# A change to a kernel

A Trainium2 kernel in Tile. Each change is traced through the code before it is run; then its result is given, and at the end why.

## The inputs

From the reference program:

~~~python
D_MODEL = 1024
BATCH = 1
SEQ = 1024
DEPTH = 1
EPS = 1e-6
CONV_WIDTH = 4
N_BRANCHES = 3
GMLP_WIDTH = D_MODEL
GMLP_GROUPS = 8
GMLP_GROUP_DIM = GMLP_WIDTH // GMLP_GROUPS
GMLP_CHUNK = 128
LRU_WIDTH = D_MODEL
LRU_HEADS = 8
LRU_HEAD_DIM = LRU_WIDTH // LRU_HEADS
LRU_C = 8.0
SSD_WIDTH = D_MODEL
SSD_HEAD_DIM = 64
SSD_HEADS = SSD_WIDTH // SSD_HEAD_DIM
SSD_GROUPS = 4
SSD_HEADS_PER_GROUP = SSD_HEADS // SSD_GROUPS
SSD_STATE = 128
SSD_CHUNK = 128
SSD_CONV_DIM = SSD_WIDTH + 2 * SSD_GROUPS * SSD_STATE
MLP_HIDDEN = 4 * D_MODEL
GMLP_IN = 2 * GMLP_WIDTH
LRU_IN = 2 * LRU_WIDTH
SSD_IN = SSD_WIDTH + SSD_CONV_DIM + SSD_HEADS
GATE_IN = N_BRANCHES * D_MODEL
D_IN = GMLP_IN + LRU_IN + SSD_IN + GATE_IN
SPLIT_POINTS = (GMLP_IN,
                GMLP_IN + LRU_IN,
                GMLP_IN + LRU_IN + SSD_WIDTH,
                GMLP_IN + LRU_IN + SSD_WIDTH + SSD_CONV_DIM,
                GMLP_IN + LRU_IN + SSD_IN)
~~~

The reference program's inputs, by name, type and shape:

~~~text
x: float32 [1, 1024, 1024]
norm_mix_g: float32 [1, 1024]
w_in: float32 [1, 1024, 10256]
b_gate: float32 [1, 3, 1024]
gmlp_ln_g: float32 [1, 1024]
gmlp_ln_b: float32 [1, 1024]
gmlp_w_s: float32 [1, 8, 128, 128]
gmlp_b_s: float32 [1, 8, 128]
lru_conv_w: float32 [1, 4, 1024]
lru_conv_b: float32 [1, 1024]
lru_w_r: float32 [1, 8, 128, 128]
lru_b_r: float32 [1, 1024]
lru_w_i: float32 [1, 8, 128, 128]
lru_b_i: float32 [1, 1024]
lru_lambda: float32 [1, 1024]
ssd_conv_w: float32 [1, 4, 2048]
ssd_conv_b: float32 [1, 2048]
ssd_dt_bias: float32 [1, 16]
ssd_a_log: float32 [1, 16]
ssd_d: float32 [1, 16]
ssd_norm_g: float32 [1, 1024]
w_branch_a: float32 [1, 1024, 1024]
w_branch_b: float32 [1, 1024, 1024]
w_branch_c: float32 [1, 1024, 1024]
w_out: float32 [1, 1024, 1024]
norm_mlp_g: float32 [1, 1024]
w_mlp_up: float32 [1, 1024, 4096]
w_mlp_down: float32 [1, 4096, 1024]
final_norm_g: float32 [1024]
~~~

## The kernel

This version passes the check below. Parts that the changes do not touch are left out, as marked.

~~~python
from contextlib import ExitStack
import concourse.bass as bass
import concourse.tile as tile
from concourse import mybir
from concourse._compat import with_exitstack
from concourse.masks import make_identity
F32 = mybir.dt.float32
F32R = mybir.dt.float32r
I32 = mybir.dt.int32
AF = mybir.ActivationFunctionType
ALU = mybir.AluOpType
ENG = mybir.EngineType
IN_ORDER = {ENG.PE, ENG.Activation}
P = 128
T = 1024
D = 1024
KD = D // P
# ... lines 18 to 28 left out
def trunk_kernel(ctx: ExitStack, tc: tile.TileContext, x, norm_mix_g, w_in, b_gate, gmlp_ln_g, gmlp_ln_b,
                 gmlp_w_s, gmlp_b_s, lru_conv_w, lru_conv_b, lru_w_r, lru_b_r, lru_w_i, lru_b_i, lru_lambda,
# ... lines 31 to 38 left out
    rawp = ctx.enter_context(tc.tile_pool(name="raw", bufs=2))
    small = ctx.enter_context(tc.tile_pool(name="small", bufs=1))
    auxp = ctx.enter_context(tc.tile_pool(name="auxps", bufs=4, space=bass.MemoryType.PSUM))
# ... lines 42 to 51 left out
    lrup = vectors.enter_context(tc.tile_pool(name="lruw", bufs=1))
# ... lines 53 to 57 left out
    def act(shape=(P, T), dt=F32):
        return pools[0].tile(list(shape), dt, tag="act", name=nm("a"))
    def half_(shape=(P, HF), dt=F32):
        return halfp.tile(list(shape), dt, tag="half", name=nm("h"))
    def aux():
        return auxp.tile([P, HF], F32, tag="aux", name=nm("aux"))
# ... lines 64 to 75 left out
        raw = pool.tile([P, 2, HF], F32, tag="raw", name=nm("raw")) if pool else act((P, 2, HF))
# ... lines 77 to 123 left out
    def transpose_rows(row):
        ps = [rowsp.tile([P, HF], F32, tag="rps", name=nm("rps")) for _ in range(2)]
        for k in range(KD):
# ... lines 127 to 139 left out
    def v_weights(bi, k2s=range(4), eng=None, cast=None):
# ... lines 141 to 143 left out
        for k2 in k2s:
# ... lines 145 to 149 left out
            else:
                for k in range(2):
                    hi, lo = half_(dt=F32R), half_(dt=F32R)
                    split(hi[:, :nt], lo[:, :nt], raw[:, k, :nt], eng, cast)
                    out_.append((hi[:, :nt], lo[:, :nt]))
        return out_
    X = Pairs(lambda shape, dt_: xp.tile(list(shape), dt_, tag="xn", name=nm("xn")))
# ... lines 157 to 162 left out
        ps = aux()
# ... lines 164 to 201 left out
    def v_matmuls(bi, wk, c, ps, ks):
        c0, n, has_dt = VBLOCKS[bi]
        nt = n + (16 if has_dt else 0)
        for k in ks:
            for i, (a, w) in enumerate(((0, 0), (0, 1), (1, 0))):
                mm(ps[:, :nt], X.tok(a, k, c), wk[k][w], start=(k == 0 and i == 0), stop=(k == KD - 1 and i == 2))
    def v_chunk(bi, wk, c):
        c0, n, has_dt = VBLOCKS[bi]
        nt = n + (16 if has_dt else 0)
        ps = aux()
        v_matmuls(bi, wk, c, ps, range(KD))
# ... lines 213 to 220 left out
        ps, sq = v_ps[c], act()[:, :n]
# ... lines 222 to 228 left out
    with tc.manual_schedule():
        rows, v_ps, xt = [], [None] * NCH, [None] * NCH
        def row_load(c):
            rows.append(act())
# ... lines 233 to 252 left out
        g2c = base.tile([P, 2 * KD], F32, name="g2c")
# ... lines 254 to 266 left out
        def v_start(c, ks):
            if ks[0] == 0:
                v_ps[c] = aux()
            v_matmuls(0, wv0, c, v_ps[c], ks)
        ps, gps = aux(), aux()
# ... lines 272 to 360 left out
    ts(out=vh, in0=va, scalar1=0.5, scalar2=None, op0=ALU.mult)
    scw = const.tile([P, 64], F32, name="scw")
    ts(out=scw, in0=vb, scalar1=0.5, scalar2=None, op0=ALU.mult)
    nlam = const.tile([P, 8], F32, name="nlam")
    ts(out=nlam, in0=va[:, LAM:LAM + 8], scalar1=-1.0, scalar2=None, op0=ALU.mult)
    spl = const.tile([P, 8], F32, name="spl")
    softplus(spl, nlam)
    s1 = const.tile([P, 8], F32, name="s1")
    ts(out=s1, in0=spl, scalar1=-2.0, scalar2=None, op0=ALU.mult)
    s2 = const.tile([P, 8], F32, name="s2")
    ts(out=s2, in0=spl, scalar1=-4.0, scalar2=None, op0=ALU.mult)
    def position_weights():
        wps = [aux() for _ in range(2)]
        for i in range(8):
            nc.tensor.transpose(out=wps[i // 4][:, i % 4 * P:(i % 4 + 1) * P], in_=wT[:, i, :], identity=ident)
        wsum, one_r = [act((P, 2, HF), F32R) for _ in range(2)], act(dt=F32R)[:, :P]
        actv(one_r, ones, AF.Copy)
        for q in range(2):
            split(wsum[q][:, 0], wsum[q][:, 1], wps[q])
            actv(wT[:, q * 4:q * 4 + 4, :], wps[q].rearrange("p (c n) -> p c n", c=4), AF.Copy)
        yield
        for q in range(2):
            ps = aux()
            for i in range(2):
                mm(ps, one_r, wsum[q][:, i], start=(i == 0), stop=(i == 1))
            for i in range(4):
                g = q * 4 + i
                stt(out=bs[:, g, :], in0=ps[:, i * P:(i + 1) * P], scalar=vh[:, LNB + g:LNB + g + 1], in1=bs[:, g, :], op0=ALU.mult, op1=ALU.add)
    wv2 = v_weights(2)
    positions = position_weights()
    for c in range(NCH):
        v_chunk(1, wv1, c)
        if c in (2, 5):
            next(positions, None)
    sub = ALU.subtract
    def w4(shape=(P, T), dt=F32):
        return wp.tile(list(shape), dt, tag="w", name=nm("wt"))
    def r4(shape=(P, T), dt=F32):
        return rawp.tile(list(shape), dt, tag="raw", name=nm("rt"))
    def seventh(ps, lhs, rhs, new):
        n = 0
        for kk in range(4):
            for l, r in ((0, 0), (0, 1), (1, 0)):
                mm(ps, lhs[l][kk], rhs[r][kk], start=(new and n == 0), stop=(n == 11), skip_group_check=not new)
                n += 1
    class Weights:
        def __init__(self, src, col, new):
            self.new = new
            self.a, self.b = r4((P, KD, P)), act((P, KD, P))
            for t, c0 in ((self.a, col), (self.b, col + P)):
                nc.sync.dma_start(out=t, in_=src[:, c0:c0 + P].rearrange("(k p) e -> p k e", p=P))
            self.op = {}
        def both(self, names, t):
            hi, lo = self.new((P, KD, P), F32R), self.new((P, KD, P), F32R)
            split(hi, lo, t)
            for i, n in enumerate(names):
                self.op[n] = [[p[:, 4 * i + kk, :] for kk in range(4)] for p in (hi, lo)]
        def cast1(self):
            self.both(("A11", "A12"), self.a)
        def sums1(self):
            self.s12, self.s34 = act((P, KD, P)), act((P, KD, P))
            tt(out=self.s12[:, 0:4], in0=self.b[:, 0:4], in1=self.b[:, 4:8], op=ALU.add)
            tt(out=self.s34[:, 0:4], in0=self.a[:, 0:4], in1=self.b[:, 0:4], op=sub)
        def sums2(self):
            tt(out=self.s12[:, 4:8], in0=self.s12[:, 0:4], in1=self.a[:, 0:4], op=sub)
            tt(out=self.s34[:, 4:8], in0=self.a[:, 4:8], in1=self.s12[:, 4:8], op=sub)
        def cast12(self):
            self.both(("S1", "S2"), self.s12)
        def cast34(self):
            self.both(("S3", "S4"), self.s34)
        def cast22(self):
            t = act((P, KD, P), F32R)
            split(t[:, 0:4], t[:, 4:8], self.b[:, 4:8])
            self.op["A22"] = [[t[:, 4 * p + kk, :] for kk in range(4)] for p in range(2)]
    def wtile(src):
        raw = rawp.tile([P, KD, P], F32, tag="raw", name=nm("raw"))
        nc.sync.dma_start(out=raw, in_=src.rearrange("(k p) e -> p k e", p=P))
        hi = wp.tile([P, KD, P], F32R, tag="w", name=nm("wh"))
        lo = wp.tile([P, KD, P], F32R, tag="w", name=nm("wl"))
        actv(hi, raw, AF.Copy)
        actv(lo, hi.bitcast(F32), AF.Copy, scale=-1.0)
        nc.gpsimd.dma_start(out=lo, in_=raw, accum_op=ALU.add)
        return hi, lo
    queue, ready, pending = [], [], []
    def unit(src, a, post):
        queue.append((src, a, post))
    def later(gen):
        pending.append(gen)
    def step():
        for g_ in list(pending):
            try:
                next(g_)
            except StopIteration:
                pending.remove(g_)
    def ahead(n):
        while len(ready) < min(n, len(queue)):
            ready.append(wtile(queue[len(ready)][0]))
    def product(ps, w, a, halves=(0, 1)):
        n = 0
        for k in range(KD):
            for wi, ai in ((0, 0), (0, 1), (1, 0)):
                for h in halves:
                    mm(ps[:, hsl(h)], w[wi][:, k, :], a.rhs(ai, k, h), start=(n == 0), stop=(n == 3 * KD - 1))
                n += 1
    def one_unit():
        ahead(AHEAD + 1)
        src, a, post = queue.pop(0)
        w = ready.pop(0)
        ps = mainp.tile([P, T], F32, tag="ps", name=nm("ps"))
        product(ps, w, a)
        post(ps)
        step()
    def run():
        while queue:
            one_unit()
    def unit_in(col, post):
        unit(w_in[:, col:col + P], X, post)
    def conv(dst, ps, taps, bias):
        actv(dst, ps, AF.Identity, scale=taps[3], bias=bias)
        for j in (1, 2, 3):
            stt(out=dst[:, j:], in0=ps[:, :T - j], scalar=taps[3 - j], in1=dst[:, j:], op0=ALU.mult, op1=ALU.add)
    yd = {b: dram.tile([KD, P, T], F32, name=f"y{b}_d") for b in "abc"}
    gd = [dram.tile([KD, P, T], F32, name=f"g{b}_d") for b in range(3)]
    yr_d = dram.tile([KD, P, T], F32, name="yr_d")
    hr_d = dram.tile([KD, P, T], F32, name="hr_d")
    dt = const.tile([P, NCH, 16], F32, name="dt")
    na = const.tile([P, 16], F32, name="na")
    adt = const.tile([P, NCH, 16], F32, name="adt")
    etot = const.tile([P, P], F32, name="etot")
    w2 = const.tile([P, NCH, 16], F32, name="w2")
    acs_d = dram.tile([2, P, P], F32, name="acs_d")
    acs_v = acs_d.rearrange("t (c h) l -> t c h l", h=16)
    def dt_stages():
        softplus(dt.rearrange("p c h -> p (c h)"), dtr.rearrange("p c h -> p (c h)"))
        tc.keep_in_program_order(actv(na, al, AF.Exp))
        ts(out=adt, in0=dt, scalar1=-1.0, scalar2=None, op0=ALU.mult)
        tt(out=adt, in0=adt, in1=na.unsqueeze(1).to_broadcast([P, NCH, 16]), op=ALU.mult)
        yield
        adt_f = adt.rearrange("p c h -> p (c h)")
        ps_a = aux()
        mm(ps_a[:, :P], tri, adt_f, start=True, stop=True)
        mm(ps_a[:, P:2 * P], ones, adt_f, start=True, stop=True)
        nc.vector.tensor_copy(out=acs, in_=ps_a[:, :P])
        actv(etot, ps_a[:, P:2 * P], AF.Exp)
        w2f = w2.rearrange("p c h -> p (c h)")
        tt(out=w2f, in0=ps_a[:, P:2 * P], in1=acs, op=ALU.subtract)
        actv(w2f, w2f, AF.Exp)
        tt(out=w2f, in0=w2f, in1=dt.rearrange("p c h -> p (c h)"), op=ALU.mult)
        yield
        ps_t = aux()
        nc.tensor.transpose(out=ps_t[:, :P], in_=acs, identity=ident)
        acsT = act((P, 2, P))
        nc.vector.tensor_copy(out=acsT[:, 0, :], in_=ps_t[:, :P])
        actv(acsT[:, 1, :], ps_t[:, :P], AF.Exp)
        nc.gpsimd.dma_start(out=acs_d.rearrange("t r l -> r t l"), in_=acsT)
        yield
    decays = dt_stages()
    next(decays)
    later(decays)
    def ssd_units(g):
        S = {}
        def xbc(key, ct):
            def post(ps):
                c = act()
                conv(c, ps, [scw[:, j * 16 + ct:j * 16 + ct + 1] for j in range(4)], vh[:, SCB + ct:SCB + ct + 1])
                t = act()
                actv(t, c, AF.Tanh)
                stt(out=c, in0=t, scalar=1.0, in1=c, op0=ALU.add, op1=ALU.mult)
                S[key] = c
                if key == "x1":
                    later(ssd_stages(g, S))
            unit_in(C_XBC + ct * P, post)
        xbc("b", 8 + g)
        xbc("c", 12 + g)
        xbc("x0", 2 * g)
        xbc("x1", 2 * g + 1)
    def ssd_stages(g, S):
        Bf, Cf, Xf = S["b"], S["c"], (S["x0"], S["x1"])
        hs = slice(4 * g, 4 * g + 4)
        Bt = act((P, NCH, P))
        xdt, xw, E, cb, pv, er = {}, {}, {}, {}, {}, {}
        def tok(c):
            return slice(c * P, (c + 1) * P)
        def chunks_into(q):
            return min(2, NCH - 1 - 2 * q)
        def rows_in(half):
            for q in (2 * half, 2 * half + 1):
                e = E[q] = act((P, 2, 4, P))
                for cc in range(2):
                    nc.gpsimd.dma_start(out=e[:, cc], in_=acs_v[0, 2 * q + cc, hs, :].partition_broadcast(P))
        def s1_(half):
            for j in range(2):
                t = er[half, j] = half_((P, 4, P))
                for h in range(2):
                    c0 = 4 * half + (half == 0)
                    nc.gpsimd.dma_start(out=t[64 * h:64 * h + 64, c0 - 4 * half:], in_=acs_v[1, c0:half * 4 + 4, 4 * g + 2 * j + h, :].partition_broadcast(64))
            for q in (2 * half, 2 * half + 1):
                ps = aux()
                for cc in range(2):
                    for j in range(2):
                        o = cc * 256 + j * P
                        nc.tensor.transpose(out=ps[:, o:o + P], in_=Xf[j][:, tok(2 * q + cc)], identity=ident)
                ev = ps.rearrange("p (c h d) -> p c h d", c=2, h=4)
                xdt[q], xw[q] = half_((P, 2, 4, 64)), half_((P, 2, 4, 64))
                tt(out=xdt[q], in0=ev, in1=dt[:, 2 * q:2 * q + 2, hs].unsqueeze(3).to_broadcast([P, 2, 4, 64]), op=ALU.mult)
                n = chunks_into(q)
                tt(out=xw[q][:, :n], in0=ev[:, :n], in1=w2[:, 2 * q:2 * q + n, hs].unsqueeze(3).to_broadcast([P, n, 4, 64]), op=ALU.mult)
            ps = aux()
            nt = 4 - half
            for i in range(nt):
                nc.tensor.transpose(out=ps[:, tok(i)], in_=Bf[:, tok(half * 4 + i)], identity=ident)
            actv(Bt[:, half * 4:half * 4 + nt, :], ps[:, :nt * P].rearrange("p (c n) -> p c n", c=nt), AF.Copy)
            cb[half] = aux()
            for i in range(4):
                c = half * 4 + i
                mm(cb[half][:, tok(i)], Bf[:, tok(c)], Cf[:, tok(c)], start=True, stop=True)
            cbm = half_((P, 4, P))
            tt(out=cbm, in0=cb[half].rearrange("p (c l) -> p c l", c=4), in1=tri.unsqueeze(1).to_broadcast([P, 4, P]), op=ALU.mult)
            for q in (2 * half, 2 * half + 1):
                e = E[q]
                for cc in range(2):
                    for h in range(4):
                        col = (2 * q + cc) * 16 + 4 * g + h
                        actv(e[:, cc, h, :], e[:, cc, h, :], AF.Relu, scale=-1.0, bias=acs[:, col:col + 1])
                actv(e, e, AF.Exp, scale=-1.0)
                for cc in range(2):
                    i = (2 * q + cc) % 4
                    tt(out=e[:, cc], in0=e[:, cc], in1=cbm[:, i].unsqueeze(1).to_broadcast([P, 4, P]), op=ALU.mult)
        def s2_(half):
            for q in (2 * half, 2 * half + 1):
                if q == 0:
                    pv[0] = half_((P, 2, 256))
                st = aux()
                for cc in range(chunks_into(q)):
                    mm(st[:, cc * 256:cc * 256 + 256], Bt[:, 2 * q + cc, :], xw[q][:, cc].rearrange("p h d -> p (h d)"), start=True, stop=True)
                for cc in range(chunks_into(q)):
                    c = 2 * q + cc
                    if cc == 1:
                        pv[q + 1] = half_((P, 2, 256))
                    dst = pv[(c + 1) // 2][:, (c + 1) % 2, :]
                    if c == 0:
                        nc.vector.tensor_copy(out=dst, in_=st[:, :256])
                        continue
                    for h in range(4):
                        col = c * 16 + 4 * g + h
                        o = slice(h * 64, h * 64 + 64)
                        stt(out=dst[:, o], in0=pv[q][:, cc, o], scalar=etot[:, col:col + 1],
                            in1=st[:, cc * 256 + h * 64:cc * 256 + h * 64 + 64], op0=ALU.mult, op1=ALU.add)
        def s3_(half):
            c0 = P * (half == 0)
            for j in range(2):
                yo, yi = aux(), aux()
                for i in range(c0 // P, 4):
                    c = half * 4 + i
                    mm(yo[:, tok(i)], pv[c // 2][:, c % 2, j * P:(j + 1) * P], Cf[:, tok(c)], start=True, stop=True)
                for i in range(4):
                    c = half * 4 + i
                    for h in range(2):
                        mm(yi[64 * h:64 * h + 64, tok(i)], xdt[c // 2][:, c % 2, 2 * j + h, :], E[c // 2][:, c % 2, 2 * j + h, :], start=True, stop=True)
                y, x_ = er[half, j].rearrange("p c l -> p (c l)"), Xf[j][:, hsl(half)]
                d = dcol[:, 2 * g + j:2 * g + j + 1]
                tt(out=y[:, c0:], in0=yo[:, c0:], in1=y[:, c0:], op=ALU.mult)
                tt(out=y[:, c0:], in0=yi[:, c0:], in1=y[:, c0:], op=ALU.add)
                if c0:
                    stt(out=y[:, :c0], in0=x_[:, :c0], scalar=d, in1=yi[:, :c0], op0=ALU.mult, op1=ALU.add)
                stt(out=y[:, c0:], in0=x_[:, c0:], scalar=d, in1=y[:, c0:], op0=ALU.mult, op1=ALU.add)
                nc.gpsimd.dma_start(out=yr_d[2 * g + j][:, hsl(half)], in_=y)
        rows_in(0)
        yield
        if g:
# ... lines 631 to 640 stand in the diff
        s2_(1)
        yield
        s3_(1)
    PLAIN = 6
    def lru_units(h):
        S = {}
        def post_x(ps):
# ... lines 648 to 655 stand in the diff
            for half in range(2):
                p_ = half_(dt=F32R), half_(dt=F32R)
                split(p_[0], p_[1], xb[:, hsl(half)])
                S["xs"].append(p_)
            if h < PLAIN:
                later(stages(False))
            else:
                v_group(h - PLAIN)
        def post_g(ps):
            S["g2"] = act()
            gelu2(S["g2"], ps, T)
            later(stages(True))
            if h == 7:
                later(mix(0))
        def stages(gated):
            if not gated:
                yield
            xb, w = S["xb"], S["w"]
            y = act()
            for half in range(2):
                tk = hsl(half)
                tri_ = []
                for q in range(2):
                    ps = aux()
                    for n, (wi, ai) in enumerate(((0, 0), (0, 1), (1, 0))):
                        mm(ps, w[wi][:, q * P:(q + 1) * P], S["xs"][half][ai], start=(n == 0), stop=(n == 2))
                    t = half_()
                    o = (LBR, LBI)[q] + h
                    actv(t, ps, AF.Tanh, scale=0.5, bias=vh[:, o:o + 1])
                    tri_.append(t)
                tr, ti = tri_
                m = half_()
                actv(m, tr, AF.Exp, scale=s2[:, h:h + 1], bias=s2[:, h:h + 1])
                actv(tr, tr, AF.Tanh, scale=s1[:, h:h + 1], bias=s1[:, h:h + 1])
                stt(out=m, in0=m, scalar=1.0, in1=tr, op0=ALU.add, op1=ALU.mult)
                stt(out=tr, in0=m, scalar=2.0, in1=m, op0=ALU.add, op1=ALU.mult)
                actv(m, m, AF.Identity, bias=1.0)
                actv(tr, tr, AF.Sqrt, scale=-1.0 / 16)
                stt(out=ti, in0=ti, scalar=1.0, in1=xb[:, tk], op0=ALU.add, op1=ALU.mult)
                tt(out=ti, in0=ti, in1=tr, op=ALU.mult)
                nc.vector.tensor_tensor_scan(out=y[:, tk], data0=m, data1=ti, initial=(0.0 if half == 0 else y[:, HF - 1:HF]),
                                             op0=ALU.mult, op1=ALU.add)
            if gated:
                tt(out=S["g2"], in0=y, in1=S["g2"], op=ALU.mult)
                nc.gpsimd.dma_start(out=yd["b"][h], in_=S["g2"])
            else:
                nc.gpsimd.dma_start(out=hr_d[h], in_=y)
        unit_in(C_XB + h * P, post_x)
        if h >= PLAIN:
            unit_in(C_GATE + h * P, post_g)
    v_of = {}
    def v_group(g):
        if g < 8:
            v_of[g] = act((P, NCH, P))
            nc.gpsimd.dma_start(out=v_of[g], in_=vn_d[:, g * P:(g + 1) * P].rearrange("(c p) d -> p c d", p=P))
    ya = {}
    def mix(g):
        vg = v_of.pop(g)
        y = ya[g] = act()
        for half in range(2):
            ps = aux()
            for i in range(4):
                mm(ps[:, i * P:(i + 1) * P], vg[:, half * 4 + i, :], wT[:, g, :], start=True, stop=True)
            stt(out=y[:, hsl(half)].rearrange("p (c t) -> p c t", t=P), in0=ps.rearrange("p (c t) -> p c t", t=P),
                scalar=vh[:, LNG + g:LNG + g + 1], in1=bs[:, g, :].unsqueeze(1).to_broadcast([P, 4, P]), op0=ALU.mult, op1=ALU.add)
        yield
    def gmlp_unit(g):
        def post(ps):
            u2, y = act(), ya.pop(g)
            gelu2(u2, ps, T)
            tt(out=y, in0=y, in1=u2, op=ALU.mult)
            nc.gpsimd.dma_start(out=yd["a"][g], in_=y)
            if g + 1 < 8:
                later(mix(g + 1))
            v_group(g + 2)
            if g == 0:
                later(x_forms())
            elif g == 5:
                later(first_pair())
        unit_in(C_U + g * P, post)
    XF = {n: [[X.rhs(part, 4 * kh + kk, th) for kk in range(4)] for part in range(2)]
          for n, kh, th in (("B11", 0, 0), ("B21", 1, 0), ("B22", 1, 1), ("T3", 0, 1))}
    def x_forms():
# ... lines 739 to 741 left out
        for kp in range(2):
# ... lines 743 to 750 left out
            third.append(act((P, 2, 4, P)))
# ... lines 752 to 772 left out
        assert not queue
# ... lines 774 to 777 left out
    def actx():
        return actx_pool[0].tile(list(two), F32, tag="actx", name=nm("x"))
    class Pair:
# ... lines 781 to 798 left out
        def done(self, half):
            if self.kind == "t":
                nc.gpsimd.dma_start(out=self.part(gd[self.br], half), in_=self.o[half])
            else:
                later({"z": self.post_z, "g": self.post_g}[self.kind](half))
# ... lines 804 to 830 left out
            r, q = y[:, 0], y[:, 1]
            actv(r, vs, AF.Sqrt, scale=1.0 / 256, bias=eps4)
            yield
            nc.vector.reciprocal(out=r, in_=r)
            yield
            tt(out=q, in0=r, in1=r, op=ALU.mult)
            stt(out=q, in0=vs, scalar=256 * 4.0 * EPS, in1=q, op0=ALU.add, op1=ALU.mult)
            yield
            ts(out=q, in0=q, scalar1=-0.5 / 256, scalar2=1.5, op0=ALU.mult, op1=ALU.add)
            tt(out=r, in0=r, in1=q, op=ALU.mult)
            yield
            for b in range(2):
                col = SNG + self.e + b
                stt(out=o[:, b], in0=o[:, b], scalar=va[:, col:col + 1], in1=r, op0=ALU.mult, op1=ALU.mult)
            nc.gpsimd.dma_start(out=self.part(yd["c"], half), in_=o)
        def p1(self):
            self.b1 = gps.tile([P, HF], F32, tag="gps", name=nm("gps"))
            self.mul(self.b1, "A11", "B11", True)
            self.o[0] = act(two)
            actv(self.o[0][:, 0], self.b1, AF.Copy)
        def p2(self):
            b0 = gps.tile([P, HF], F32, tag="gps", name=nm("gps")) if prev else aux()
            self.mul(b0, "A12", "B21", True)
            tt(out=self.o[0][:, 0], in0=b0, in1=self.o[0][:, 0], op=ALU.add)
        def p5(self):
            self.b2 = aux()
            self.mul(self.b2, "S1", "T1", True)
            self.o[1] = act(two)
            actv(self.o[1][:, 1], self.b2, AF.Copy)
            self.gate(0, 0)
            self.rows(1)
        def p6(self):
            self.mul(self.b1, "S2", "T2", False)
            actv(self.o[1][:, 0], self.b1, AF.Copy)
        def p3(self):
            self.mul(self.b2, "S4", "B22", False)
            tt(out=self.o[1][:, 0], in0=self.b2, in1=self.o[1][:, 0], op=ALU.add)
        def p7(self):
            self.mul(self.b1, "S3", "T3", False)
            tt(out=self.o[1][:, 1], in0=self.b1, in1=self.o[1][:, 1], op=ALU.add)
            for b in range(2):
                self.gate(1, b)
            self.done(1)
            self.rows(0)
        def p4(self):
            self.mul(self.b1, "A22", "T4", False)
            self.gate(0, 1, self.b1)
            self.done(0)
    pairs = [(br, e) for br in (2, 1, 0) for e in range(0, KD, 2)]
    pairs = [("t",) + p_ for p_ in pairs]
    for i in range(3):
        pairs.insert(5 * i + 1, ("z", 0, 2 * i))
        pairs.insert(5 * i + 4, ("g", 0, 2 * i))
    pairs.insert(15, ("z", 0, 6))
    cur = []
    def first_pair():
        z = Pair(*pairs.pop(0))
        cur.append(z)
        yield
        z.w.cast1()
        z.w.sums1()
        z.w.sums2()
        yield
        z.w.cast12()
    for r, heads in enumerate(((0, 1), (2, 3), (4, 5), (6, 7))):
        ssd_units(r)
        for h in heads:
            lru_units(h)
    for g in range(8):
        gmlp_unit(g)
    ahead(AHEAD)
    v_block(2, wv2)
    vn_d = dram.tile([T, D], F32, name="vn_d")
    for c in range(NCH):
        st = sm(12, "bst")
        for i in range(2):
            nc.vector.bn_stats(out=st[:, 6 * i:6 * i + 6], in_=v2[c][:, hsl(i)])
        mv = sm(2, "bmv")
        nc.vector.bn_aggr(out=mv, in_=st.rearrange("p (a b) -> p a b", b=6))
        rs = sm(1, "lrs")
# ... lines 911 to 919 stand in the diff
    late, more = [], []
    def act3(shape=(P, T), dt=F32):
        return late[0].tile(list(shape), dt, tag="act3", name=nm("b"))
    def act1(shape=(P, T), dt=F32):
        return more[0].tile(list(shape), dt, tag="act1", name=nm("c"))
    BRANCHES = (("c", 2, w_branch_c), ("b", 1, w_branch_b), ("a", 0, w_branch_a))
    ORDER = (("A12", "B21"), ("A11", "B11"), ("S1", "T1"), ("S4", "B22"), ("S2", "T2"), ("S3", "T3"), ("A22", "T4"))
    NM = len(BRANCHES) * len(ORDER)
    L, R, OP, gate_in, merged, prior, mps, defer = {}, {}, {}, {}, {}, {}, {}, {}
    last = []
    M = Pairs(act3)
    def w_view(b, name, h):
        eh, kh = int(name[1]) - 1, int(name[2]) - 1
        r0 = kh * HF + 256 * h
        return BRANCHES[b][2][0][r0:r0 + 256, hsl(eh)].rearrange("(k p) e -> p k e", p=P)
    def y_view(b, name, h):
        kh, th = int(name[1]) - 1, int(name[2]) - 1
        return yd[BRANCHES[b][0]][4 * kh + 2 * h:4 * kh + 2 * h + 2, :, hsl(th)].rearrange("k p t -> p k t")
    def w_load(b, name, new, key=None):
        L[b, key or name] = [new(two) for _ in range(2)]
        for h, t in enumerate(L[b, key or name]):
            nc.sync.dma_start(out=t, in_=w_view(b, name, h))
    def y_load(b, name):
        R[b, name] = [act1(two) for _ in range(2)]
        for h, t in enumerate(R[b, name]):
            nc.sync.dma_start(out=t, in_=y_view(b, name, h))
    def y_first(b, new):
        R[b, "first"] = [new(two, F32R) for _ in range(2)]
        for h, t in enumerate(R[b, "first"]):
            nc.sync.dma_start(out=t.bitcast(F32), in_=y_view(b, "B21", h))
    def gate_load(b, eh, th):
        for j in range(2):
            t = gate_in[b, eh, th, j] = act(two)
            e = 4 * eh + 2 * j
            nc.scalar.dma_start(out=t, in_=gd[BRANCHES[b][1]][e:e + 2, :, hsl(th)].rearrange("e p t -> p e t"))
    def add_into(out_, in_):
        nc.gpsimd.dma_start(out=out_, in_=in_, accum_op=ALU.add)
    def sums_load(b):
        w_load(b, "A21", w4, "S")
        for h in range(2):
            add_into(L[b, "S"][h], w_view(b, "A22", h))
    def op_new(b, i, side):
        if b == 0 and i == 0:
            return act
        if i == 0:
            return act3 if side == 0 else act1
        if b == 2:
            return {(2, 1): act, (4, 1): act, (5, 1): act1, (6, 0): act, (6, 1): act1}.get((i, side), act3)
        return act3
    def make(b, i, s):
        side, h = (s // 2) ^ (i == 3), s % 2
        new = op_new(b, i, side)
        pr = OP.setdefault((b, i), ([], []))[side]
        if side == 0:
            src = L[b, ("A12", "A11", "S", "A12", "S", "A21", "A22")[i]][h]
            hi, lo = new(two, F32R), new(two, F32R)
            split(hi, lo, src)
            if i == 2:
                actv(src, src, AF.Copy, scale=-1.0)
                add_into(src, L[b, "A11"][h])
                for k in range(2 * h):
                    add_into(L[b, "A12"][k], L[b, "S"][k])
            elif i == 4:
                t = L[b, "A21"][h]
                tt(out=t, in0=L[b, "A11"][h], in1=t, op=sub)
        elif i == 0:
            lo = R[b, "first"][h]
            hi = new(two, F32R)
            split(hi, lo, lo.bitcast(F32))
        else:
            hi, lo = new(two, F32R), new(two, F32R)
            split(hi, lo, R[b, ("", "B11", "B11", "B22", "B11", "B12", "B21")[i]][h])
            r = lambda name: R[b, name][h]
            if i == 1:
                tt(out=r("B11"), in0=r("B12"), in1=r("B11"), op=sub)
            elif i == 3:
                tt(out=r("B11"), in0=r("B11"), in1=r("B22"), op=sub)
                tt(out=r("B12"), in0=r("B22"), in1=r("B12"), op=sub)
            elif i == 4:
                tt(out=r("B21"), in0=r("B21"), in1=r("B11"), op=ALU.add)
        pr.append((hi, lo))
# ... lines 1001 to 1033 left out
    def finish(b, r, q, j, t):
# ... lines 1035 to 1046 left out
        else:
# ... lines 1048 to 1050 left out
            else:
                last.append(lambda: to_operand(q, j, t))
    def collect(b, r, p, ps):
# ... lines 1054 to 1059 left out
        q, of = {1: ((0, 0), 0), 4: ((0, 1), 3), 5: ((1, 1), 2), 6: ((1, 0), None)}[r]
        g = gate_in[b, q[0], q[1], j]
        if of is None:
            stt(out=g[:, s], in0=g[:, s], scalar=1.0, in1=ps, op0=ALU.add, op1=ALU.mult)
        else:
            t = prior[b, of, j]
# ... lines 1066 to 1076 left out
        ps = mps[(0, 1, 2, 2, 1, 1, 1)[r], p]
# ... lines 1078 to 1102 left out
    actx_pool.append(gx.enter_context(tc.tile_pool(name="actx", bufs=4, reuse_waits="tile")))
    z, prev = cur.pop(), None
    with tc.manual_schedule():
        z.w.cast22()
        while z:
# ... lines 1108 to 1110 left out
            step()
            z.p2()
            if prev:
                step()
# ... lines 1115 to 1121 left out
            step()
# ... lines 1123 to 1127 left out
            step()
# ... lines 1129 to 1135 left out
            step()
# ... lines 1137 to 1141 left out
            step()
# ... lines 1143 to 1145 left out
            step()
            prev, z = z, nxt
    assert not pending
    gx.close()
    for n in list(XF):
# ... lines 1151 to 1153 left out
    more.append(mixers.enter_context(tc.tile_pool(name="act1", bufs=12, reuse_waits="tile")))
    normed.close()
    late.append(ctx.enter_context(tc.tile_pool(name="act3", bufs=16, side="right", reuse_waits="tile")))
    with tc.manual_schedule():
# ... lines 1158 to 1166 left out
    with tc.manual_schedule():
# ... lines 1168 to 1179 left out
    def residual(c):
        h = act()
        nc.scalar.dma_start(out=h, in_=x[c * P:(c + 1) * P, :])
        H.append(h)
# ... lines 1184 to 1191 left out
    def out_products(ps, nb, c, ks):
        for k in ks:
            for a, w in ((0, 0), (0, 1), (1, 0)):
                mm(ps, M.tok(a, k, c), wo[nb][k][w], start=(k == 0 and a + w == 0), stop=(k == KD - 1 and a == 1))
    def add_half(c, nb, ps):
        tt(out=H[c][:, hsl(nb)], in0=ps, in1=H[c][:, hsl(nb)], op=ALU.add)
    with tc.manual_schedule():
# ... lines 1199 to 1209 left out
        for c in range(4, NCH):
            ps = aux()
            out_products(ps, 0, c, range(KD))
# ... lines 1213 to 1228 left out
    def transpose_plain(xn, c):
        th = c // 4
        for q in range(2):
# ... lines 1232 to 1235 left out
            for i in range(4):
# ... lines 1237 to 1239 left out
                actv(Nf[th, k // 2][:, k % 2, (c % 4) * P:(c % 4 + 1) * P], ps[:, i * P:(i + 1) * P], AF.Identity, scale=g2c[:, KD + k:KD + k + 1])
    forms = {}
    def form(name, ts_, new):
        pr = []
        for t in ts_:
            hi, lo = new((P, 2, HF), F32R), new((P, 2, HF), F32R)
            split(hi, lo, t)
            pr.append((hi, lo))
# ... lines 1248 to 1319 left out
    NJ = NF // KD
# ... lines 1321 to 1339 left out
    def dn_prepare(n):
# ... lines 1341 to 1349 left out
        for h in range(2):
# ... lines 1351 to 1354 left out
            w.append((hi, lo))
# ... lines 1356 to 1369 left out
        for h in range(2):
            hi, lo = act3((P, 2, HF), F32R), act3((P, 2, HF), F32R)
            split(hi, lo, rows[h])
            u.append((hi, lo))
# ... lines 1374 to 1393 left out
        seventh(ps, lhs, w, i in (0, 2, 3))
# ... lines 1395 to 1400 left out
    def plain_weights():
        pr = []
        for b in range(2):
            t = r4((P, KD, P))
            nc.sync.dma_start(out=t, in_=w_up[:, b * P:(b + 1) * P].rearrange("(k p) e -> p k e", p=P))
            hi, lo = w4((P, KD, P), F32R), w4((P, KD, P), F32R)
            pr.append((t, hi, lo))
        return pr
    def plain(z, b, half, w):
        ps = (aux2 if half == 0 else aux)()
        n = 0
        for k in range(KD):
            f = forms[f"B{k // 4 + 1}{half + 1}"]
            for l, r in ((0, 0), (0, 1), (1, 0)):
                mm(ps, w[1 + l][:, k, :], f[r][k % 4], start=(n == 0), stop=(n == 3 * KD - 1))
# ... lines 1416 to 1419 left out
    with tc.manual_schedule():
        xns, weights = [], {}
        for c in range(NCH):
# ... lines 1423 to 1426 left out
            out_products(ps, 1, c, range(4, KD))
            add_half(c, 1, ps)
            xns.append(norm_scale(H[c]))
# ... lines 1430 to 1571 left out
        def out_half(c, nb, eng, queue):
# ... lines 1573 to 1577 left out
            queue.dma_start(out=out[c * P:(c + 1) * P, hsl(nb)], in_=o)
# ... lines 1579 to 1639 left out
_INS = ['x', 'norm_mix_g', 'w_in', 'b_gate', 'gmlp_ln_g', 'gmlp_ln_b', 'gmlp_w_s', 'gmlp_b_s', 'lru_conv_w',
        'lru_conv_b', 'lru_w_r', 'lru_b_r', 'lru_w_i', 'lru_b_i', 'lru_lambda', 'ssd_conv_w', 'ssd_conv_b',
# ... lines 1642 to 1644 left out
def kernel(**inputs):
# ... lines 1646 to 1652 left out
    for name in _INS:
        a = _np.ascontiguousarray(inputs[name])
        arrays[f"in_{name}_dram"] = a
        args.append(nc.dram_tensor(f"in_{name}_dram", a.shape, _mybir.dt.from_np(a.dtype), kind="ExternalInput").ap())
    for i, (shape, dtype) in enumerate(_OUTS):
        dt = _mybir.dt.from_np(_np.dtype(dtype))
        args.append(nc.dram_tensor(f"out_{i}_dram", shape, dt, kind="ExternalOutput").ap())
# ... lines 1660 to 1663 left out
~~~

## The check

Each version is built for the chip and then run in the instruction-level simulator with its race detector on. The run must end, and the outputs must be finite and agree with the reference within bounds. A version can fail by a data race, a semaphore race, a deadlock, NaN or inf, wrong values, a read of memory that it has not written, or a refusal by the build. The simulator fills memory that was never written with NaN and refuses most reads of bytes that still belong to an earlier tile. Tile gives a tile its slot at its first write; tiles of one tag take their slots in the order in which the code first writes them, while other ready work may be reordered; a deadlock over slots is found when the kernel is built.

## Change 1, to the kernel above

~~~diff
--- before.py
+++ after.py
@@ -631,10 +631,10 @@
             yield
         s1_(0)
         yield
-        rows_in(1)
         s2_(0)
         yield
         s3_(0)
+        rows_in(1)
         yield
         s1_(1)
         yield
@@ -648,8 +648,8 @@
             xb = S["xb"] = act()
             conv(xb, ps, [va[:, LCW + j * 8 + h:LCW + j * 8 + h + 1] for j in range(4)], va[:, LCB + h:LCB + h + 1])
             wraw = lrup.tile([P, 256], F32, tag="lr", name=nm("lr"))
-            tc.keep_in_program_order(nc.sync.dma_start(out=wraw[:, :P], in_=lru_w_r[0, h]))
-            tc.keep_in_program_order(nc.sync.dma_start(out=wraw[:, P:], in_=lru_w_i[0, h]))
+            nc.sync.dma_start(out=wraw[:, :P], in_=lru_w_r[0, h])
+            nc.sync.dma_start(out=wraw[:, P:], in_=lru_w_i[0, h])
             S["w"] = [lrup.tile([P, 256], F32R, tag=f"lw{i}", name=nm("lw")) for i in range(2)]
             split(S["w"][0], S["w"][1], wraw)
             S["xs"] = []
@@ -911,9 +911,10 @@
         rsqrt_col(rs, mv[:, 1:2], 1.0, 4.0 * EPS)
         ts(out=v2[c], in0=v2[c], scalar1=mv[:, 0:1], scalar2=rs, op0=ALU.subtract, op1=ALU.mult)
         nc.gpsimd.dma_start(out=vn_d[c * P:(c + 1) * P, :], in_=v2[c])
-    run()
-    while pending:
-        step()
+    with tc.manual_schedule():
+        run()
+        while pending:
+            step()
     wide.close()
     gatep = ExitStack()
     gps = gatep.enter_context(tc.tile_pool(name="gateps", bufs=4, space=bass.MemoryType.PSUM, reuse_waits="tile"))
~~~

### Trace

1. The hunks in order.
 - `ssd_stages`: `rows_in(1)` moves from before `s2_(0)` to after `s3_(0)`. It touches E[2] and E[3] (tag "act"), filled by DMA from `acs_d`.
 - `post_x`: two sync DMAs into `wraw` (pool `lrup`, tag "lr") lose `tc.keep_in_program_order`.
 - `run()` and the drain loop over `pending` go inside `tc.manual_schedule()`. This touches every instruction of the unit phase: tags "w", "raw", "act", "half", "aux", "ps", "lr", "lw0", "lw1".

2. `rows_in(1)`. Does anything read E[2] or E[3] before the new place? `s2_(0)` reads Bt and xw. `s3_(0)` reads `E[c // 2]` for c = 0..3, so only E[0] and E[1]. The first reader is `s1_(1)`, at `e = E[q]` for q = 2, 3, one yield after the new place. The dictionary is filled in time, and two "act" tiles live for less time. `acs_d` is written by the third stage of `decays`, at the step of unit 2, while `rows_in(0)` of g = 0 comes at the step of unit 4. This hunk closes.

3. The `wraw` DMAs. Both halves are written before `split(S["w"][0], S["w"][1], wraw)`, and Tile tracks that read after write. Inside the manual block their order is written order anyway, so dropping the marker loses no data order.

4. The manual block: written order now binds, and ready work can no longer be moved ahead. The question is whether any tile's first write waits for a read that the code writes later. For "ps", `one_unit` allocates one tile and `post(ps)` consumes it at once. For "raw", each `wtile` ends with its own accumulate DMA. For "w", `ahead(AHEAD + 1)` holds AHEAD + 1 pairs before the product. AHEAD and the size of `wp` are left out, so that count stays open.

5. Pool `lrup` is printed: `tc.tile_pool(name="lruw", bufs=1)`. Tags "lw0" and "lw1" therefore have one slot each. They are written in `post_x` by `split(S["w"][0], S["w"][1], wraw)` and read in `stages` by `mm(ps, w[wi][:, q * P:(q + 1) * P], ...)`. Units in order: 1 b, 2 c, 3 x0, 4 x1, 5 xb of head 0, 6 xb of head 1, 7 b of group 1.
 - Unit 5: `post_x` writes lw0/lw1 for head 0 and calls `later(stages(False))`. The `step()` of unit 5 runs it to `if not gated: yield`, with no matmul yet.
 - Unit 6: product, then `post(ps)` is `post_x` of head 1, which writes lw0/lw1 again. Only after that does `step()` resume `stages` of head 0, whose twelve matmuls read the old lw0/lw1.
 So head 1's write needs head 0's release, and all those readers are written after it. The same holds for heads 2/3 and 4/5.

6. Could separate engine queues still carry it through, with PE going on while the other engines wait? The PE order after unit 6's product must be followed. `pending` holds `ssd_stages(0)` before `stages` of head 0. It ran `rows_in(0)` at unit 4 and `s1_(0)` at unit 5, so at unit 6 it runs `s2_(0)`: st for q = 0 and q = 1, two "aux" tiles. They are emptied by `nc.vector.tensor_copy` and `stt`. `stages` of head 0 then needs four "aux" tiles (2 halves × 2 q), each emptied by `actv(t, ps, AF.Tanh, ...)`. `auxp` has bufs=4.

7. Are Vector and Scalar free at that point? The body of `split` is left out, but its default form also takes `wps[q]` from PSUM, which the Trainium skill (PSUM page) says GpSimd and DMA cannot touch. The default therefore runs on Scalar and Vector. The engine that writes lw0 of head 1 stops there, and the other follows on lw1 or on the `p_` splits behind it, since the remainder depends on hi. Both queues are strict FIFO by the skill's tensor-engine page. The evacuations of st and the Tanh ops stand behind those splits. PE fills two "aux" tiles with st and two with head 0's first half; the third group of head 0 gets no slot. lw0 of head 0 is never released. The cycle stands under per-engine order too, and under one global order it closes earlier.

8. Why the earlier form escapes: without the manual block, `s2_(0)`'s Vector evacuations can be moved ahead of the waiting split, and head 0's four groups then fit the four "aux" slots. Program order removes that freedom.

9. Remaining places. `first_pair` takes one "raw" slot at the step of gmlp unit 5; its readers come at the next step, and at most one `wtile` raw lies between, so two slots suffice. `x_forms` is partly left out. No unwritten read or unordered access appears, since Tile still emits the semaphores.

10. Weighing: the moved `rows_in(1)` and the dropped markers are sound. The manual block turns the one-slot "lw0"/"lw1" hand-over from head 0 to head 1 into a wait on later work. That happens on every schedule, and the build's slot allocation should meet it first. The residual doubt is the hidden body of `split`. The forecast is a deadlock over slots.

Verdict before the run: it deadlocks (chance of passing: 8 in 100).

### Result

The version deadlocked.

~~~text
DeadlockException: Deadlock detected!
Tile aux_311_2170 (needed by I-2171, InstMatmult from kernel.py::681) is waiting for a slot of tag 'aux' of pool 'auxps' (bufs=4); all of that tag's slots are held by aux_301_2126, aux_303_2135, aux_306_2148, aux_308_2154.
Tile lw_294_2113 (needed by I-2115, InstActivation from kernel.py::106) is waiting for a slot of tag 'lw0' of pool 'lruw' (bufs=1); all of that tag's slots are held by lw_271_1978.
Tile raw_356_2467 (needed by I-2468, InstDMACopy from kernel.py::437) is waiting for a slot of tag 'raw' of pool 'raw' (bufs=2); all of that tag's slots are held by raw_316_2193, raw_339_2345.
If the tiles on a line above must be live at the same time, raise bufs= for their tag or give some of them another tag.
  line 1661, in kernel: with _tile.TileContext(nc) as tc:
~~~

## Trying a fix

Steps 5 to 7 found it: lw_294 is head 1's "lw0", lw_271 head 0's, and aux_311 opens head 0's third group behind st's aux_301 and aux_303. Filling each head's operands in `stages`, beside their readers, ends the overlap without another slot.

~~~diff
--- before.py
+++ after.py
@@ -648,14 +648,4 @@
             xb = S["xb"] = act()
             conv(xb, ps, [va[:, LCW + j * 8 + h:LCW + j * 8 + h + 1] for j in range(4)], va[:, LCB + h:LCB + h + 1])
-            wraw = lrup.tile([P, 256], F32, tag="lr", name=nm("lr"))
-            nc.sync.dma_start(out=wraw[:, :P], in_=lru_w_r[0, h])
-            nc.sync.dma_start(out=wraw[:, P:], in_=lru_w_i[0, h])
-            S["w"] = [lrup.tile([P, 256], F32R, tag=f"lw{i}", name=nm("lw")) for i in range(2)]
-            split(S["w"][0], S["w"][1], wraw)
-            S["xs"] = []
-            for half in range(2):
-                p_ = half_(dt=F32R), half_(dt=F32R)
-                split(p_[0], p_[1], xb[:, hsl(half)])
-                S["xs"].append(p_)
             if h < PLAIN:
                 later(stages(False))
@@ -671,13 +661,20 @@
             if not gated:
                 yield
-            xb, w = S["xb"], S["w"]
+            xb = S["xb"]
+            wraw = lrup.tile([P, 256], F32, tag="lr", name=nm("lr"))
+            nc.sync.dma_start(out=wraw[:, :P], in_=lru_w_r[0, h])
+            nc.sync.dma_start(out=wraw[:, P:], in_=lru_w_i[0, h])
+            w = [lrup.tile([P, 256], F32R, tag=f"lw{i}", name=nm("lw")) for i in range(2)]
+            split(w[0], w[1], wraw)
             y = act()
             for half in range(2):
                 tk = hsl(half)
+                xs = half_(dt=F32R), half_(dt=F32R)
+                split(xs[0], xs[1], xb[:, tk])
                 tri_ = []
                 for q in range(2):
                     ps = aux()
                     for n, (wi, ai) in enumerate(((0, 0), (0, 1), (1, 0))):
-                        mm(ps, w[wi][:, q * P:(q + 1) * P], S["xs"][half][ai], start=(n == 0), stop=(n == 2))
+                        mm(ps, w[wi][:, q * P:(q + 1) * P], xs[ai], start=(n == 0), stop=(n == 2))
                     t = half_()
                     o = (LBR, LBI)[q] + h
~~~

Each `stages` body now writes "lr", "lw0" and "lw1" and finishes their reads in one step, so head 1 waits only on earlier work. The operand splits move too, so two heads no longer hold eight "half" tiles together. No pool grows. The remaining risk is that manual order exposes another shortage, in "act", "half" or "w", whose sizes are left out; a pass is somewhat more likely than not. Chance of passing: 66 in 100.

The patched version passed the check.

The patched version passes, so filling and reading "lr", "lw0" and "lw1" within one resumption of `stages` cures the fault in the check; it was not run on a chip. The manual block and both other hunks stay, none proven alone. For all eight heads it gives up preparing weights and operands a unit ahead: for heads 6 and 7 too, `post_x` filled them one unit before the `step()` that runs their `stages`. The run does not show whether moving the "half" splits was needed. The code shows no further place to mend.

## Why change 1 failed

The rule, from the code and the message: inside `with tc.manual_schedule():` each engine keeps written order, so a tile's first write must not wait for readers that the code writes later on a path that it blocks. Before the change the one-slot hand-over was the same, but Vector could likely empty the `st` tiles ahead of the waiting splits, which left the four "aux" slots to head 0's four groups.

On a chip. The build stops while the instructions are being ordered, so no program exists and nothing reaches a chip.

The trace in hindsight. Steps 5 to 7 decided it, and they hold.

The message settles step 7's doubt in part: the stuck write of "lw0" is an InstActivation, so `split` writes it on Scalar. That PE got as far as the third group shows order kept per engine, not one global order. That Vector stands behind the same splits remains likely, because the body of `split` is left out.

The patched version keeps the moved `rows_in(1)`, the dropped markers and the manual block, and it passes. That agrees with steps 2 and 3, though no run tested either hunk alone. It also answers step 4's open count for "w" and step 9's guess about `first_pair`: neither deadlocks in the patched version. Step 8's account of the earlier kernel remains likely. The message's "raw" wait is likely a consequence of the cycle, since `wtile` needs casts behind the stuck Scalar, and it is gone although the "raw" pool was not touched.

To carry over. When a loop of units with deferred generators is put under a manual schedule, check for each tag of n slots whether a tile's first write is written before the last readers of the tile n places before it; here n is one. Such a hand-over deadlocks only if those readers, or anything they wait for, wait for that write or stand behind it in a queue. Here that meant counting the "aux" slots the readers need while the Scalar and Vector queues stand still.
